# A change to a kernel

A Trainium2 kernel in Tile. Each change is traced through the code before it is run; then its result is given, and at the end why.

## The inputs

From the reference program:

~~~python
D_MODEL = 1024
BATCH = 1
SEQ = 256
DEPTH = 4
N_MIXERS = 3
HEAD_DIM = 64
RMS_EPS = 1e-6
NSA_HEADS = 16
NSA_GROUPS = 4
NSA_REP = NSA_HEADS // NSA_GROUPS
NSA_KV = NSA_GROUPS * HEAD_DIM
CMP_BLOCK = 32
CMP_STRIDE = 16
CMP_HIDDEN = 256
SLC_BLOCK = 64
SLC_TOPK = 16
WINDOW = 512
WIN_QBLOCK = 128
NSA_Q_CHUNK = 64
NSA_IN = NSA_HEADS * HEAD_DIM + 6 * NSA_KV + 3 * NSA_HEADS
NSA_SPLITS = [NSA_HEADS * HEAD_DIM + i * NSA_KV for i in range(7)]
MOBA_HEADS = 16
MOBA_BLOCK = 256
MOBA_TOPK = 3
MOBA_Q_CHUNK = 32
CONV_WIDTH = 3
D_FF = -(-8 * D_MODEL // (3 * 256)) * 256
kernel_name = "hybrid_nsa_moba_shortconv_trunk"
_drawn_inputs = setup_inputs
def setup_inputs(seed: int = 0) -> dict:
    key = jax.random.key(seed)
    ks = jax.random.split(key, 20)
    f32 = jnp.float32
    n_a = (DEPTH + 2) // 3
    n_b = (DEPTH + 1) // 3
    n_c = DEPTH // 3
    def w(k, shape, fan_in):
        return jax.random.normal(k, shape, f32) * (fan_in ** -0.5)
    def gain(k, shape):
        return 1.0 + 0.02 * jax.random.normal(k, shape, f32)
    return {
        "x": jax.random.normal(ks[0], (BATCH, SEQ, D_MODEL), f32),
        "norm_mix": gain(ks[1], (DEPTH, D_MODEL)),
        "norm_ffn": gain(ks[2], (DEPTH, D_MODEL)),
        "norm_final": gain(ks[3], (D_MODEL,)),
        "ffn_w_gate": w(ks[4], (DEPTH, D_MODEL, D_FF), D_MODEL),
        "ffn_w_up": w(ks[5], (DEPTH, D_MODEL, D_FF), D_MODEL),
        "ffn_w_down": w(ks[6], (DEPTH, D_FF, D_MODEL), D_FF),
        "nsa_w_in": w(ks[7], (n_a, D_MODEL, NSA_IN), D_MODEL),
        "nsa_w_out": w(ks[8], (n_a, NSA_HEADS * HEAD_DIM, D_MODEL), NSA_HEADS * HEAD_DIM),
        "nsa_cmp_pos_k": 0.1 * jax.random.normal(ks[9], (n_a, CMP_BLOCK, HEAD_DIM), f32),
        "nsa_cmp_pos_v": 0.1 * jax.random.normal(ks[10], (n_a, CMP_BLOCK, HEAD_DIM), f32),
        "nsa_cmp_k_w1": w(ks[11], (n_a, CMP_BLOCK * HEAD_DIM, CMP_HIDDEN), CMP_BLOCK * HEAD_DIM),
        "nsa_cmp_k_w2": w(ks[12], (n_a, CMP_HIDDEN, HEAD_DIM), CMP_HIDDEN),
        "nsa_cmp_v_w1": w(ks[13], (n_a, CMP_BLOCK * HEAD_DIM, CMP_HIDDEN), CMP_BLOCK * HEAD_DIM),
        "nsa_cmp_v_w2": w(ks[14], (n_a, CMP_HIDDEN, HEAD_DIM), CMP_HIDDEN),
        "moba_w_in": w(ks[15], (n_b, D_MODEL, 3 * MOBA_HEADS * HEAD_DIM), D_MODEL),
        "moba_w_out": w(ks[16], (n_b, MOBA_HEADS * HEAD_DIM, D_MODEL), MOBA_HEADS * HEAD_DIM),
        "conv_w_in": w(ks[17], (n_c, D_MODEL, 3 * D_MODEL), D_MODEL),
        "conv_w": w(ks[18], (n_c, CONV_WIDTH, D_MODEL), CONV_WIDTH),
        "conv_w_out": w(ks[19], (n_c, D_MODEL, D_MODEL), D_MODEL),
    }
def setup_inputs(seed=0):
    import zlib
    import numpy as np
    out = dict(_drawn_inputs(seed))
    spreads = {}
    factors = {'norm_final': 3.001, 'nsa_cmp_pos_k': 6.399}
    for name, (base, spread) in spreads.items():
        noise = np.random.default_rng([zlib.crc32(name.encode()), seed]).standard_normal(out[name].shape)
        drawn = base * np.exp(spread * noise) if base else spread * noise
        out[name] = __import__('jax').numpy.asarray(drawn.astype(out[name].dtype))
    for name, factor in factors.items():
        out[name] = (out[name] * factor).astype(out[name].dtype)
    return out
~~~

## The kernel

This version passes the check below.

~~~python
from contextlib import ExitStack
import numpy as np
import concourse.bass as bass
import concourse.tile as tile
from concourse import mybir
from concourse.masks import make_identity
F32 = mybir.dt.float32
F32R = mybir.dt.float32r
AF = mybir.ActivationFunctionType
OP = mybir.AluOpType
AX = mybir.AxisListType
PSUM = bass.MemoryType.PSUM
P = 128
D = 1024
S = 256
KT = D // P
NT = S // P
DFF = 2816
FT = DFF // P
DH = 64
EPS = 1e-6
QSCALE = 0.125
NEG = -3.0e38
PART = 8
LAYERS = range(4)
AHEAD = 5
RAW_BUFS = 4
W_BUFS = 5
PR_BUFS = 4
FF_BUFS = 24
ROW_BUFS = 7
PT_BUFS = 5
PS_BUFS = {"A": 4, "B": 3, "C": 1}
NSA_ORDER = ("A K0 q K3 F q F K1 F q F E G K2 q C c0 s D q s T t0 V q s T P q P s T P q T s "
             "c1 s P T t1 s P T s P T P T P").split()
MOBA_ORDER = ("V0 k k V1 q q k k s s q q T s k q s P T k T P q s P T q q P T k s T k s P s P T T P P").split()
LO = {"V": "vp", "q": "vp", "nsa_out": "p", "moba_out": "vvvp", "G": "vvp", "K": "vp", "A": "vp", "moba_q": "p", "moba_V": "vp", "moba_k": "vvvp"}
HI = {"q": "aav", "A": "aav", "G": "aav", "K": "av", "nsa_out": "a", "moba_out": "v", "moba_k": "avv", "moba_V": "aav", "moba_q": "avv", "V": "a"}
OUT_BANKS = "AAAB"
CMP_BANK = "B"
GELU = "vector"
CONE = "vector"
NPAIR = 8
NCMP = 15
TANH_C = 0.7978845608028654
class Kernel:
    def __init__(self, ctx, tc, ap):
        self.tc, self.nc, self.ap = tc, tc.nc, ap
        self.const = ctx.enter_context(tc.tile_pool(name="const", bufs=1))
        self.wp = ctx.enter_context(tc.tile_pool(name="wp", bufs=3))
        self.work = ctx.enter_context(tc.tile_pool(name="work", bufs=2))
        self.ps = ctx.enter_context(tc.tile_pool(name="ps", bufs=2, space=PSUM))
        self.pos = 0
        self.raw = {}
        self.parts = {}
        self.nblk = ap["w"].shape[0]
        self.names = [step for step, name, _, c in stream()
                      for _ in range(len(c) // P * (FT if name == "ffn_w_down" else 4 if step == "F" else KT))][::PART]
        self.n = 0
    def uid(self, s):
        self.n += 1
        return f"{s}_{self.n}"
    def sb(self, shape, tag, dt=F32, bufs=2):
        return self.work.tile(shape, dt, tag=tag, name=self.uid(tag), bufs=bufs)
    def ff(self, shape, dt=F32R):
        return self.work.tile(shape, dt, tag="ff", name=self.uid("ff"), bufs=FF_BUFS)
    def row(self):
        return self.sb([P, S], "row", bufs=ROW_BUFS)
    def bank(self, tag):
        return self.ps.tile([P, 512], F32, tag=tag, name=self.uid("ps" + tag), bufs=PS_BUFS[tag])
    def load_part(self, q, cut=1):
        t = self.wp.tile([P, PART * P], F32, tag="raw", name=f"raw{q}", bufs=RAW_BUFS)
        n = PART * P // cut
        for i in range(cut):
            self.nc.sync.dma_start(t[:, i * n:(i + 1) * n], self.ap["w"][q, :, i * n:(i + 1) * n])
        self.raw[q] = t
    def split_part(self, q):
        nc = self.nc
        if self.names[q] == "F":
            t = self.wp.tile([P, PART * P], F32, tag="whi", name=f"wf{q}", bufs=W_BUFS)
            nc.sync.dma_start(t, self.ap["w"][q])
            self.parts[q] = (t, t)
            return
        if q not in self.raw:
            self.load_part(q)
        src = self.raw.pop(q)
        hi = self.wp.tile([P, PART * P], F32R, tag="whi", name=f"whi{q}", bufs=W_BUFS)
        lo = self.wp.tile([P, PART * P], F32R, tag="wlo", name=f"wlo{q}", bufs=W_BUFS)
        lo_eng, hi_eng = (e.get(self.names[q], d) for e, d in ((LO, "v"), (HI, "a")))
        eng = {"p": nc.gpsimd, "v": nc.vector}[lo_eng[q % len(lo_eng)]]
        copy = {"a": nc.scalar.copy, "v": nc.vector.tensor_copy}[hi_eng[q % len(hi_eng)]]
        n = PART * P // (2 if q < 4 else 1)
        for o in range(0, PART * P, n):
            c = slice(o, o + n)
            copy(hi[:, c], src[:, c])
            eng.tensor_tensor(out=lo[:, c], in0=src[:, c], in1=hi[:, c].bitcast(F32), op=OP.subtract)
        self.parts[q] = (hi, lo)
    def take(self, n=1):
        q, o = divmod(self.pos, PART)
        assert o + n <= PART
        for x in range(q, min(q + AHEAD, self.nblk)):
            if x not in self.parts:
                self.split_part(x)
        self.pos += n
        hi, lo = self.parts[q]
        return hi[:, o * P:(o + n) * P], lo[:, o * P:(o + n) * P]
    def mm3(self, out, wt, act, first, last):
        mm = self.nc.tensor.matmul
        mm(out, wt[0], act[0], start=first, stop=False)
        mm(out, wt[0], act[1], start=False, stop=False)
        mm(out, wt[1], act[0], start=False, stop=last)
    def group(self, outs, acts):
        n = len(acts)
        for k, a in enumerate(acts):
            if k == n - 1 and self.sums is None:
                self.rms_sums()
            for o in outs:
                self.mm3(o, self.take(), (a[:, 0, :], a[:, 1, :]), k == 0, k == n - 1)
    def split(self, dst, src):
        self.nc.scalar.copy(dst[:, 0], src)
        self.nc.vector.tensor_tensor(out=dst[:, 1], in0=src, in1=dst[:, 0].bitcast(F32), op=OP.subtract)
    def prep(self, k, norm):
        nc = self.nc
        h = self.h[k]
        g = self.gain[:, norm, k:k + 1]
        if k == 0:
            self.at = [None] * KT
            self.scaled_rows = []
            self.ssq = None
        if norm < 8:
            a = self.work.tile([P, 2, S], F32R, tag="at", name=self.uid("at"), bufs=8)
            nc.vector.tensor_scalar(a[:, 0, :], h, g, None, op0=OP.mult)
            nc.vector.scalar_tensor_tensor(a[:, 1, :], h, g, a[:, 0, :].bitcast(F32), op0=OP.mult, op1=OP.subtract)
            self.at[k] = a
        else:
            hg = self.row()
            nc.vector.tensor_scalar(hg, h, g, None, op0=OP.mult)
            self.scaled_rows.append(hg)
        if k == 0:
            self.ssq = self.sb([P, S], "ssq", bufs=1)
            nc.scalar.activation(self.ssq, h, AF.Square)
            return
        sq = self.row()
        nc.scalar.activation(sq, h, AF.Square)
        if k < KT - 1:
            nc.gpsimd.tensor_tensor(out=self.ssq, in0=self.ssq, in1=sq, op=OP.add)
        else:
            self.sq = sq
    def turn_rows(self, k):
        if k == 0:
            self.turned = [[self.bank(c) for _ in range(NT)] for c in "AB"]
        for t in range(NT):
            c = slice(k % 4 * P, (k % 4 + 1) * P)
            self.nc.tensor.transpose(self.turned[k // 4][t][:, c], self.scaled_rows[k][:, t * P:(t + 1) * P],
                                     self.ident)
    def rms_sums(self):
        nc = self.nc
        pt = self.sums = self.bank("C" if self.norm == 8 else "B")
        for t in range(NT):
            c = slice(t * P, (t + 1) * P)
            nc.tensor.matmul(pt[:, t:t + 1], self.ssq[:, c], self.ones, start=True, stop=False)
            nc.tensor.matmul(pt[:, t:t + 1], self.sq[:, c], self.ones, start=False, stop=True)
    def rms_tokens(self):
        nc = self.nc
        v = self.sb([P, NT], "var")
        nc.vector.tensor_scalar(v, self.sums[:, :NT], 1.0 / D, EPS, op0=OP.mult, op1=OP.add)
        self.rstd = self.sb([P, NT], "rstd")
        nc.gpsimd.tensor_tensor(out=self.rstd, in0=v, in1=self.mhalf, op=OP.pow)
    def rms_rows(self):
        nc = self.nc
        pb = self.bank("B")
        for t in range(NT):
            nc.tensor.transpose(pb[:, t * P:(t + 1) * P], self.rstd[:, t:t + 1].to_broadcast([P, P]), self.ident)
        self.rb = self.sb([P, S], "rb", bufs=1)
        nc.vector.tensor_copy(self.rb, pb[:, :S])
    def begin(self, norm):
        self.norm, self.sums, self.rstd, self.rb = norm, None, None, None
        self.late = []
        return self.at
    def project(self, puts, at):
        ps = [self.bank("AABB"[i])[:, :S] for i in range(len(puts))]
        self.group(ps, at)
        self.late += zip(puts, ps)
        if self.rstd is None:
            self.rms_tokens()
            return
        if self.rb is None:
            self.rms_rows()
        for put, p in self.late:
            put(p)
        self.late = []
    def out_proj(self, acts, norm):
        m = 0
        for n in (4, 1, 1, 1, 1):
            ps = [self.bank(OUT_BANKS[i])[:, :S] for i in range(n)]
            self.group(ps, acts)
            for i, p in enumerate(ps):
                h = self.h[m + i]
                self.nc.vector.tensor_tensor(out=h, in0=p, in1=h, op=OP.add)
            for i in range(n):
                self.prep(m + i, norm)
            if norm == 8:
                for k in range(max(m - 4, 0), m + n - 4):
                    self.turn_rows(k)
            m += n
    def ffn(self, norm):
        nc = self.nc
        hs, at = [], self.begin(norm)
        def act(gu):
            sg, hf = self.row(), self.row()
            nc.scalar.activation(sg, gu[:, 0, :], AF.Silu)
            nc.vector.tensor_tensor(out=hf, in0=sg, in1=gu[:, 1, :], op=OP.mult)
            h2 = self.ff([P, 2, S])
            self.split(h2, hf)
            hs.append(h2)
        def products():
            p = self.bank("A").rearrange("p (a s) -> p a s", a=2)
            self.group([p[:, 0, :]], at)
            self.group([p[:, 1, :]], at)
            return p
        ps = [self.bank(c)[:, :S] for c in "AABB"]
        self.group(ps, at)
        self.rms_tokens()
        p = products()
        self.rms_rows()
        for f in range(2):
            gu = self.sb([P, 2, S], "gu")
            for i in range(2):
                nc.vector.tensor_tensor(out=gu[:, i, :], in0=ps[2 * f + i], in1=self.rb, op=OP.mult)
            act(gu)
        for f in range(2, FT):
            p = p if f == 2 else products()
            gu = self.sb([P, 2, S], "gu")
            nc.vector.tensor_tensor(out=gu, in0=p, in1=self.rb[:, None, :].to_broadcast([P, 2, S]), op=OP.mult)
            act(gu)
        self.out_proj(hs, norm + 1)
    def scaled(self, p):
        f = self.row()
        self.nc.vector.tensor_tensor(out=f, in0=p, in1=self.rb, op=OP.mult)
        return f
    def values(self, at, put):
        ws = [self.take(4) for _ in range(KT)]
        ps = [self.bank("A") for _ in range(NT)]
        mm = self.nc.tensor.matmul
        for k, a in enumerate(at):
            if k == KT - 1 and self.sums is None:
                self.rms_sums()
            for t, p in enumerate(ps):
                s = slice(t * P, (t + 1) * P)
                mm(p, a[:, 0, s], ws[k][0], start=(k == 0), stop=False)
                mm(p, a[:, 0, s], ws[k][1], start=False, stop=False)
                mm(p, a[:, 1, s], ws[k][0], start=False, stop=(k == KT - 1))
        if self.rstd is None:
            self.rms_tokens()
        for t, p in enumerate(ps):
            put(t, p)
    def softmax(self, cols, gates):
        nc = self.nc
        pr = self.sb([P, 3 * S], "pr", bufs=PR_BUFS)
        mn = self.sb([P, 4], "mn", bufs=3)
        den = self.sb([P, 4], "den", bufs=3)
        rc = self.sb([P, 4], "rc", bufs=3)
        for j, (src, c) in enumerate(cols):
            n = c.stop - c.start
            nc.vector.tensor_tensor_reduce(pr[:, c], src, self.mask[:, S - n:], -QSCALE, 3.0e38, OP.add, OP.min,
                                           mn[:, j:j + 1])
        for j, (src, c) in enumerate(cols):
            nc.scalar.activation(pr[:, c], pr[:, c], AF.Exp, bias=mn[:, j:j + 1],
                                 scale=-1.0, accum_out=den[:, j:j + 1])
        nc.vector.reciprocal(rc, den)
        for j, (src, c) in enumerate(cols):
            nc.gpsimd.tensor_scalar(pr[:, c], pr[:, c], rc[:, j:j + 1], gates[j], op0=OP.mult, op1=OP.mult)
        return pr
    def steps(self, order, does):
        n = {}
        for step in order:
            k = step[0]
            n[k] = int(step[1:]) if step[1:] else n.get(k, -1) + 1
            does[k](n[k])
    def put_keys(self, dst, p):
        nc = self.nc
        f = self.scaled(p)
        for i in range(2):
            r = slice(i * DH, (i + 1) * DH)
            nc.scalar.copy(dst[r, 0, i, :], f[r])
            nc.vector.tensor_tensor(out=dst[r, 1, i, :], in0=f[r], in1=dst[r, 0, i, :].bitcast(F32), op=OP.subtract)
    def pad_keys(self):
        for kt in self.keys:
            for a in range(2):
                self.nc.gpsimd.memset(kt[(1 - a) * DH:(2 - a) * DH, :, a, :].bitcast(F32), 0.0)
    def moba(self, norm):
        nc, at = self.nc, self.begin(norm)
        mm = nc.tensor.matmul
        v = [[], []]
        def put_values(t, p):
            r = self.rstd[:, t:t + 1]
            for c in range(2):
                x = self.ff([P, 2, S])
                src = p[:, c * S:(c + 1) * S]
                nc.scalar.activation(x[:, 0, :], src, AF.Identity, scale=r)
                nc.vector.scalar_tensor_tensor(x[:, 1, :], src, r, x[:, 0, :].bitcast(F32), op0=OP.mult,
                                               op1=OP.subtract)
                v[t].append(x)
        qs, outs, prs, pend = [], [], [], []
        def project_k(p):
            self.project([lambda x: self.put_keys(self.keys[p % 4], x)], at)
        def project_q(p):
            q = self.ff([P, 2, S])
            self.project([lambda x: self.split(q, self.scaled(x))], at)
            qs.append(q)
        def scores(p):
            q, kt = qs[p], self.keys[p % 4]
            s = []
            for t in range(NT):
                n = (t + 1) * P
                o = self.bank("A")[:, :2 * n].rearrange("p (a s) -> p a s", a=2)
                c = slice(t * P, (t + 1) * P)
                mm(o, q[:, 0, c], kt[:, 0, :, :n], start=True, stop=False)
                mm(o, q[:, 1, c], kt[:, 0, :, :n], start=False, stop=False)
                mm(o, q[:, 0, c], kt[:, 1, :, :n], start=False, stop=True)
                s.append(o)
            cols = [(s[t][:, i], slice((t + i) * S if t else i * P, (t + i + 1) * S if t else (i + 1) * P))
                    for t in range(NT) for i in range(2)]
            prs.append(self.softmax(cols, [1.0] * 4))
        def turn(p):
            pr = prs[p]
            b0, b1 = self.bank("B"), self.bank("B")
            for i in range(2):
                nc.tensor.transpose(b0[:, i * S:i * S + P], pr[:, i * P:(i + 1) * P], self.ident)
                o = (1 + i) * S
                nc.tensor.transpose(b0[:, i * S + P:(i + 1) * S], pr[:, o:o + P], self.ident)
                nc.tensor.transpose(b1[:, i * P:(i + 1) * P], pr[:, o + P:o + S], self.ident)
            t0 = self.sb([P, 2, 512], "pt", F32R, bufs=PT_BUFS)
            t1 = self.sb([P, 2, S], "pt", F32R, bufs=PT_BUFS)
            self.split(t0, b0)
            self.split(t1, b1[:, :S])
            pend.append((t0, t1))
        def weigh(p):
            t0, t1 = pend[p]
            o = self.bank("C")
            c = slice((p % 2) * P, (p % 2 + 1) * P)
            v0, v1 = ([v[t][p // 2][:, i, c] for i in range(2)] for t in range(2))
            self.mm3(o, v0, (t0[:, 0], t0[:, 1]), True, False)
            x = [t1[:, i].rearrange("p (a s) -> p a s", a=2) for i in range(2)]
            self.mm3(o.rearrange("p (a s) -> p a s", a=2)[:, :, P:], v1, x, False, True)
            d = self.ff([P, 2, S])
            for i in range(2):
                r = slice(i * DH, (i + 1) * DH)
                src = o[r, i * S:(i + 1) * S]
                nc.scalar.copy(d[r, 0, :], src)
                nc.vector.tensor_tensor(out=d[r, 1, :], in0=src, in1=d[r, 0, :].bitcast(F32), op=OP.subtract)
            outs.append(d)
        self.steps(MOBA_ORDER, {"V": lambda _: self.values(at, put_values), "k": project_k, "q": project_q,
                                "s": scores, "T": turn, "P": weigh})
        self.out_proj(outs, norm + 1)
    def nsa(self, j, norm):
        nc, at = self.nc, self.begin(norm)
        mm = nc.tensor.matmul
        w2 = self.sb([P, 2, 2, P], "w2", bufs=1)
        nc.sync.dma_start(w2, self.ap["w2"][j])
        pos = self.sb([P, 2, 16], "pos", bufs=1)
        nc.sync.dma_start(pos, self.ap["cpos"][j])
        xs = [self.sb([P, 656], "pt", bufs=PT_BUFS) for _ in range(2)]
        for a in range(2):
            nc.gpsimd.memset(xs[a][:, 512:], 0.0)
            x = xs[a][:, 512:640].rearrange("p (r c) -> p r c", c=16)
            for i in range(2):
                nc.vector.tensor_copy(x[:, :, i], pos[:, a, 8 * i:8 * i + 8])
        def put_raw(a, gp):
            def put(p):
                f = self.scaled(p)
                for i in range(2):
                    src = f[i * DH:(i + 1) * DH].rearrange("p (c r i) -> p i r c", i=2, r=8)
                    o = (2 * gp + i) * P
                    dst = xs[a][:, o:o + P].rearrange("p (r c) -> p r c", c=16)
                    nc.vector.tensor_copy(dst[:DH], src[:, 0])
                    nc.scalar.copy(dst[DH:], src[:, 1])
            return put
        def project_raw(_):
            self.project([put_raw(a, gp) for a in range(2) for gp in range(2)], at)
        def put_keys(b, gp):
            def put(p):
                f = self.scaled(p)
                for i in range(2):
                    kk = self.keys[2 * gp + i]
                    r, o = slice(i * DH, (i + 1) * DH), slice((1 - i) * DH, (2 - i) * DH)
                    nc.scalar.copy(kk[r, 0, b, :], f[r])
                    nc.scalar.copy(kk[o, 0, b, :], f[r])
                    for eng, d in ((nc.vector, r), (nc.gpsimd, o)):
                        eng.tensor_tensor(out=kk[d, 1, b, :], in0=f[r], in1=kk[r, 0, b, :].bitcast(F32),
                                          op=OP.subtract)
            return put
        gates = self.sb([P, NT, 48], "gates", bufs=1)
        def put_gates(p):
            f = self.scaled(p)
            pg = self.bank("B")
            for t in range(NT):
                nc.tensor.transpose(pg[:, t * P:(t + 1) * P], f[:, t * P:(t + 1) * P], self.ident)
            nc.scalar.activation(gates, pg[:, :S].rearrange("p (t c) -> p t c", t=NT)[:, :, 80:], AF.Exp, scale=-1.0)
            nc.vector.tensor_scalar(gates, gates, 1.0, None, op0=OP.add)
            nc.vector.reciprocal(gates, gates)
        qs = []
        def project_q(_):
            q = self.ff([P, 2, S])
            def put(p):
                f = self.scaled(p)
                for i in range(2):
                    r, o = slice(i * DH, (i + 1) * DH), slice((1 - i) * DH, (2 - i) * DH)
                    nc.scalar.copy(q[r, i, :], f[r])
                    nc.vector.tensor_tensor(out=q[o, i, :], in0=f[r], in1=q[r, i, :].bitcast(F32), op=OP.subtract)
            self.project([put], at)
            qs.append(q)
        hidden, vc, zk = [], [], self.zk
        pc = []
        def compress(n):
            if n == 0:
                pc.append(self.bank("B")[:, :320].rearrange("p (n c) -> p n c", n=4))
            for jj in range(4 * n, 4 * n + 4):
                w = self.take(4)[0]
                for i in range(4):
                    a, hf = divmod(i, 2)
                    x = xs[a]
                    src = bass.AP(tensor=x.tensor, offset=x.offset + jj % 8 * 16 + jj // 8,
                                  ap=[list(x.ap[0]), [P, 5], [1, 16]])
                    mm(pc[0][:, 2 * hf + a], w[:, i * P:(i + 1) * P], src, start=(jj == 0 and i == 0),
                       stop=(jj == 15), skip_group_check=True)
        def activate(_):
            eng = getattr(nc, GELU)
            p4 = pc[0]
            pb = self.sb([P, 4], "pb", bufs=1)
            nc.vector.tensor_copy(pb, p4[:, :, 64])
            x, ht = self.row(), self.row()
            x4 = x.rearrange("p (n c) -> p n c", n=4)
            nc.vector.tensor_tensor(out=x4, in0=p4[:, :, :64], in1=pb[:, :, None].to_broadcast([P, 4, DH]), op=OP.add)
            nc.scalar.activation(ht, x, AF.Square)
            eng.tensor_scalar(ht, ht, 0.044715, 1.0, op0=OP.mult, op1=OP.add)
            eng.tensor_tensor(out=ht, in0=ht, in1=x, op=OP.mult)
            nc.scalar.activation(ht, ht, AF.Tanh, scale=TANH_C)
            eng.tensor_scalar(ht, ht, 1.0, 0.5, op0=OP.add, op1=OP.mult)
            eng.tensor_tensor(out=x, in0=ht, in1=x, op=OP.mult)
            hidden.append(x.rearrange("p (i c) -> p i c", i=2))
        def compress_keys(_):
            gt = hidden[0]
            pk = self.bank("B")
            for i in range(2):
                mm(pk[:, :DH], w2[:, 0, i, :], gt[:, i, :DH], start=(i == 0), stop=(i == 1))
            src = pk[:, :DH].rearrange("p (g c) -> p g c", g=4)
            nc.scalar.copy(zk[:, :, 112:128], src)
            nc.vector.tensor_tensor(out=zk[:, :, 240:256], in0=src, in1=zk[:, :, 112:128].bitcast(F32), op=OP.subtract)
        def compress_values(_):
            gt = hidden[0]
            pv = self.bank("B")
            reps = []
            for g in range(4):
                rep = self.row().rearrange("p (i a c) -> p i a c", i=2, c=16)
                c = slice(DH + g * 16, DH + g * 16 + 16)
                nc.vector.tensor_copy(rep, gt[:, :, None, c].to_broadcast([P, 2, 8, 16]))
                reps.append(rep)
                x = self.ff([P, 4, P])
                nc.gpsimd.memset(x.bitcast(F32), 0.0)
                vc.append(x)
            for g in range(4):
                for i in range(2):
                    mm(pv[:, g * P:(g + 1) * P], reps[g][:, i].rearrange("p a c -> p (a c)"), w2[:, 1, i, :],
                       start=(i == 0), stop=(i == 1))
            for g in range(4):
                x, o = vc[g], g * P
                for r in range(4):
                    rows = slice(r * 32, (r + 1) * 32)
                    nc.scalar.copy(x[rows, r, :DH], pv[rows, o:o + DH])
                    nc.vector.tensor_tensor(out=x[rows, r, DH:], in0=pv[rows, o + DH:o + P],
                                            in1=x[rows, r, :DH].bitcast(F32), op=OP.subtract)
        ptc = self.sb([P, 4, S], "ptc", F32R, bufs=1)
        phs = []
        def compressed(gp):
            p = self.bank(CMP_BANK)
            for i in range(8):
                q = qs[4 * gp + i // 2][:, i % 2, :]
                for n, c in enumerate((112, 240)):
                    mm(p[:, :S], zk[:, 2 * gp + i // 4, c - 16 * i:c - 16 * i + P], q, start=(i == 0 and n == 0),
                       stop=(i == 7 and n == 1))
            sc = self.row()
            nc.scalar.copy(sc, p[:, :S])
            pq = self.bank(CMP_BANK)
            for t in range(NT):
                nc.tensor.transpose(pq[:, t * P:(t + 1) * P], sc[:, t * P:(t + 1) * P], self.ident)
            pc = self.row()
            p3 = pc.rearrange("p (h c) -> p h c", c=16)
            nc.vector.tensor_tensor(out=pc, in0=pq[:, :S], in1=self.cneg, op=OP.add)
            mx = self.sb([P, 16], "cmx")
            bc = mx[:, :, None].to_broadcast([P, 16, 16])
            nc.vector.tensor_reduce(out=mx, in_=p3, op=OP.max, axis=AX.X)
            nc.vector.tensor_tensor(out=p3, in0=p3, in1=bc, op=OP.subtract)
            nc.scalar.activation(pc, pc, AF.Exp, scale=QSCALE)
            getattr(nc, CONE).tensor_tensor(out=pc, in0=pc, in1=self.cone, op=OP.mult)
            nc.vector.tensor_reduce(out=mx, in_=p3, op=OP.add, axis=AX.X)
            nc.vector.tensor_scalar(mx, mx, 1e-30, None, op0=OP.max)
            nc.vector.reciprocal(mx, mx)
            m2 = mx.rearrange("p (t h) -> p t h", t=NT)
            nc.vector.tensor_tensor(out=m2, in0=m2, in1=gates[:, :, 8 * gp:8 * gp + 8], op=OP.mult)
            nc.vector.tensor_tensor(out=p3, in0=p3, in1=bc, op=OP.mult)
            ph = self.sb([P, 16, 2, 16], "ph", F32R, bufs=1)
            nc.scalar.copy(ph[:, :, 0, :], p3)
            nc.vector.tensor_tensor(out=ph[:, :, 1, :], in0=p3, in1=ph[:, :, 0, :].bitcast(F32), op=OP.subtract)
            phs.append(ph)
        def turn_compressed(gp):
            ph = phs[gp]
            pf = ph.bitcast(F32).rearrange("p (t g r) i c -> p t g (r i c)", t=NT, g=2)
            pt = self.bank(CMP_BANK)
            for g in range(2):
                for t in range(NT):
                    nc.tensor.transpose(pt[:, g * S + t * P:g * S + (t + 1) * P], pf[:, t, g, :], self.ident)
            nc.scalar.copy(ptc[:, 2 * gp:2 * gp + 2, :], pt.rearrange("p (g s) -> p g s", g=2))
        v = [[], []]
        def put_values(t, p):
            r = self.rstd[:, t:t + 1]
            for b in range(2):
                v[t].append([])
                for gp in range(2):
                    x = self.ff([P, 2, 3, DH])
                    o = b * S + gp * P
                    src = p[:, o:o + P].rearrange("p (g d) -> p g d", g=2)
                    nc.scalar.activation(x[:, :, 0::2, :], src[:, :, None, :].to_broadcast([P, 2, 2, DH]),
                                         AF.Identity, scale=r)
                    nc.vector.scalar_tensor_tensor(x[:, :, 1, :], src, r, x[:, :, 0, :].bitcast(F32), op0=OP.mult,
                                                   op1=OP.subtract)
                    v[t][b].append(x.rearrange("p g i d -> p g (i d)"))
        def scores(p):
            kk = self.keys[p // 2]
            s0 = self.bank("A").rearrange("p (i b s) -> p i b s", i=2, b=2)
            s1 = [self.bank("A").rearrange("p (b s) -> p b s", b=2) for _ in range(2)]
            for i in range(2):
                for n in range(2):
                    mm(s0[:, i], qs[p][:, i, :P], kk[:, n, :, :P], start=(n == 0), stop=(n == 1))
            for i in range(2):
                for n in range(2):
                    mm(s1[i], qs[p][:, i, P:], kk[:, n], start=(n == 0), stop=(n == 1))
            prs.append([])
            for i in range(2):
                cols = [(s0[:, i, b], slice(b * P, (b + 1) * P)) for b in range(2)]
                cols += [(s1[i][:, b], slice((1 + b) * S, (2 + b) * S)) for b in range(2)]
                h = 2 * p + i
                g = [gates[:, t, 16 * (b + 1) + h:16 * (b + 1) + h + 1] for t in range(2) for b in range(2)]
                prs[p].append(self.softmax(cols, g))
        prs, pend, outs = [], [], []
        def turn(p):
            b0, b1 = [self.bank("B") for _ in range(2)], self.bank("B")
            for i, pr in enumerate(prs[p]):
                for b in range(2):
                    c = (1 + b) * S
                    nc.tensor.transpose(b0[b][:, i * S:i * S + P], pr[:, b * P:(b + 1) * P], self.ident)
                    nc.tensor.transpose(b0[b][:, i * S + P:(i + 1) * S], pr[:, c:c + P], self.ident)
                    nc.tensor.transpose(b1[:, b * S + i * P:b * S + (i + 1) * P], pr[:, c + P:c + S], self.ident)
            t0 = []
            for b in range(2):
                x = self.sb([P, 2, 512], "pt", F32R, bufs=PT_BUFS)
                self.split(x, b0[b])
                t0.append(x)
            t1 = self.sb([P, 2, 512], "pt", F32R, bufs=PT_BUFS)
            self.split(t1, b1)
            pend.append((t0, t1))
        def weigh(p):
            g, (t0, t1) = p // 2, pend[p]
            o = self.bank("C")
            o3 = o.rearrange("p (i s) -> p i s", i=2)
            for b in range(2):
                for n in range(2):
                    c = slice(n * DH, n * DH + P)
                    mm(o, v[0][b][g // 2][:, g % 2, c], t0[b][:, n], start=(b == 0 and n == 0), stop=False)
            for b in range(2):
                for n in range(2):
                    c = slice(n * DH, n * DH + P)
                    x = t1[:, n, b * S:(b + 1) * S].rearrange("p (i s) -> p i s", i=2)
                    mm(o3[:, :, P:], v[1][b][g // 2][:, g % 2, c], x, start=False, stop=False)
            for i in range(2):
                mm(o3[:, i], vc[g][:, 2 * (p % 2) + i, :], ptc[:, g, :], start=False, stop=(i == 1))
            low = self.sb([P, 2, S], "gu")
            nc.scalar.copy(low[DH:], o3[DH:])
            f = self.row()
            for i in range(2):
                nc.vector.tensor_tensor(out=f[i * DH:(i + 1) * DH], in0=o3[:DH, i], in1=low[DH:, i], op=OP.add)
            d = self.ff([P, 2, S])
            self.split(d, f)
            outs.append(d)
        def project_keys(i):
            self.project([put_keys(i // 2, i % 2)], at)
        self.steps(NSA_ORDER, {
            "A": project_raw, "K": project_keys, "G": lambda _: self.project([put_gates], at),
            "F": compress, "E": activate, "C": compress_keys, "D": compress_values, "q": project_q,
            "c": compressed, "s": scores,
            "V": lambda _: self.values(at, put_values), "t": turn_compressed, "T": turn, "P": weigh})
        self.out_proj(outs, norm + 1)
    def conv(self, norm):
        nc, at = self.nc, self.begin(norm)
        outs = []
        def puts(c):
            cg, y = self.row(), self.row()
            zt = self.sb([P, 2 * S], "gu")
            nc.gpsimd.memset(zt[:, :2], 0.0)
            z = zt[:, 2:S + 2]
            def put_c(x):
                nc.vector.tensor_tensor(out=cg, in0=x, in1=self.rb, op=OP.mult)
                nc.gpsimd.tensor_tensor(out=cg, in0=cg, in1=self.rb, op=OP.mult)
            def put_u(x):
                nc.vector.tensor_tensor(out=z, in0=x, in1=cg, op=OP.mult)
                cw = self.cw
                nc.vector.tensor_scalar(y, z, cw[:, c, 2:3], None, op0=OP.mult)
                nc.vector.scalar_tensor_tensor(y, zt[:, 1:S + 1], cw[:, c, 1:2], y, op0=OP.mult, op1=OP.add)
                nc.vector.scalar_tensor_tensor(y, zt[:, 0:S], cw[:, c, 0:1], y, op0=OP.mult, op1=OP.add)
                nc.gpsimd.tensor_tensor(out=y, in0=y, in1=self.rb, op=OP.mult)
            def put_b(x):
                f = self.row()
                nc.vector.tensor_tensor(out=f, in0=x, in1=y, op=OP.mult)
                d = self.ff([P, 2, S])
                self.split(d, f)
                outs.append(d)
            return put_c, put_u, put_b
        for c in range(KT):
            if c == 0:
                self.project(puts(c), at)
            else:
                for put in puts(c):
                    self.project([put], at)
        self.out_proj(outs, norm + 1)
    def run(self):
        nc, const, ap = self.nc, self.const, self.ap
        self.gain = const.tile([P, 9, KT], F32, tag="gain", name="gain")
        nc.scalar.dma_start(self.gain, ap["gain"])
        self.h = []
        x = const.tile([P, KT, S], F32, tag="h", name="h")
        for k in range(KT):
            self.h.append(x[:, k, :])
        n = PART * P // 2
        for k in range(0, KT, 2):
            nc.sync.dma_start(x[:, k:k + 2, :], ap["xt"][:, k:k + 2, :])
            q = k // 4
            if k % 4 == 0:
                self.raw[q] = self.wp.tile([P, PART * P], F32, tag="raw", name=f"raw{q}", bufs=RAW_BUFS)
            c = slice(k % 4 // 2 * n, (k % 4 // 2 + 1) * n)
            nc.sync.dma_start(self.raw[q][:, c], ap["w"][q, :, c])
        for q in range(2, RAW_BUFS):
            self.load_part(q)
        def load(name, shape):
            t = const.tile(shape, F32, tag=name, name=name)
            nc.sync.dma_start(t, ap[name])
            return t
        self.mask = load("mask", [P, S])
        self.cneg = load("cneg", [P, S])
        self.cone = load("cone", [P, S])
        self.cw = load("cw", [P, KT, 3])
        self.ident = const.tile([P, P], F32, tag="ident", name="ident")
        make_identity(nc, self.ident)
        self.ones = const.tile([P, 1], F32, tag="ones", name="ones")
        nc.vector.memset(self.ones, 1.0)
        warm = const.tile([P, 1], F32, tag="warm", name="warm")
        nc.scalar.activation(warm, self.ones, AF.Exp)
        self.mhalf = const.tile([P, NT], F32, tag="mhalf", name="mhalf")
        nc.vector.memset(self.mhalf, -0.5)
        self.keys = [const.tile([P, 2, 2, S], F32R, tag=f"keys{i}", name=f"keys{i}") for i in range(4)]
        self.zk = const.tile([P, 4, 368], F32R, tag="zk", name="zk")
        nc.gpsimd.memset(self.zk.bitcast(F32), 0.0)
        for k in range(KT):
            self.prep(k, 0)
        for i in LAYERS:
            if i % 3 == 0:
                self.nsa(i // 3, 2 * i)
            elif i % 3 == 1:
                self.moba(2 * i)
            else:
                self.conv(2 * i)
            if i == 0:
                self.pad_keys()
            self.ffn(2 * i + 1)
        self.begin(8)
        for k in range(4, KT - 1):
            self.turn_rows(k)
        self.rms_sums()
        self.turn_rows(KT - 1)
        self.rms_tokens()
        for t in range(NT):
            for hf in range(2):
                o = self.ff([P, 512], F32)
                src, r = self.turned[hf][t], self.rstd[:, t:t + 1]
                if hf:
                    nc.scalar.activation(o, src, AF.Identity, scale=r)
                else:
                    nc.vector.tensor_scalar(o, src, r, None, op0=OP.mult)
                nc.sync.dma_start(ap["out"][t * P:(t + 1) * P, hf * 512:(hf + 1) * 512], o)
        assert self.pos == self.nblk * PART
def wide_tiles(w, cols):
    k, n = w.shape[0] // P, len(cols) // P
    return w[:, cols].reshape(k, P, n, P).transpose(0, 2, 1, 3).reshape(k * n, P, P)
def stream():
    r = lambda a, n: np.arange(a, a + n)
    out = lambda w, j, step: [(step, w, j, r(0, 512))] + [(step, w, j, r(m * P, P)) for m in range(4, KT)]
    s = []
    for i in LAYERS:
        j = i // 3
        n = {}
        if i % 3 == 0:
            for step in NSA_ORDER:
                k = step[0]
                n[k] = m = int(step[1:]) if step[1:] else n.get(k, -1) + 1
                cols = {"A": r(1024, 512), "K": r(1536 + m // 2 * 512 + m % 2 * P, P), "G": r(2480, P),
                        "V": np.concatenate([r(1792, 256), r(2304, 256)]), "q": r(m * P, P)}.get(k)
                if k == "F":
                    s.append((k, "nsa_cmp_w1", j, r(m * 512, 512)))
                elif cols is not None:
                    s.append((k, "nsa_w_in", j, cols))
            s += out("nsa_w_out", j, "nsa_out")
        elif i % 3 == 1:
            for step in MOBA_ORDER:
                k = step[0]
                n[k] = m = int(step[1:]) if step[1:] else n.get(k, -1) + 1
                cols = {"V": r(2048 + m * 512, 512), "k": r(1024 + m * P, P), "q": r(m * P, P)}.get(k)
                if cols is not None:
                    s.append(("moba_" + k, "moba_w_in", j, cols))
            s += out("moba_w_out", j, "moba_out")
        else:
            s.append(("conv", "conv_w_in", j, np.concatenate([r(b, P) for b in (1024, 2048, 0)])))
            for c in range(1, KT):
                s += [("conv", "conv_w_in", j, r(b + c * P, P)) for b in (1024, 2048, 0)]
            s += out("conv_w_out", j, "conv_out")
        s.append(("ffn", "ffn_gate_up", i, np.concatenate([r(c, P) for c in (0, DFF, P, DFF + P)])))
        for f in range(2, FT):
            s += [("ffn", "ffn_gate_up", i, r(b + f * P, P)) for b in (0, DFF)]
        s += out("ffn_w_down", i, "down")
    return s
def tiles(x):
    x = dict(x)
    x["ffn_gate_up"] = np.concatenate([x["ffn_w_gate"], x["ffn_w_up"]], axis=2)
    x["nsa_cmp_w1"] = np.concatenate([x["nsa_cmp_k_w1"], x["nsa_cmp_v_w1"]], axis=2)
    ts = []
    for step, name, j, c in stream():
        w = x[name][j]
        ts.append(wide_tiles(w[c], np.arange(512)) if step == "F" else wide_tiles(w, c))
    t = np.concatenate(ts)
    assert t.shape[0] % PART == 0
    return np.ascontiguousarray(t.reshape(-1, PART, P, P).transpose(0, 2, 1, 3)).reshape(-1, P, PART * P)
def layout(x):
    t = np.arange(S)
    own = np.where(np.arange(P)[:, None] >= np.arange(P)[None, :], 0.0, NEG)
    mask = np.concatenate([np.zeros((P, P)), own], axis=1).astype(np.float32)
    ends = np.arange(16) * 16 + 31
    ok = (ends[None, :] <= t[:, None]) & (np.arange(16) < NCMP)[None, :]
    ok = np.broadcast_to(ok.reshape(NT, P, 1, 16), (NT, P, 8, 16)).transpose(1, 0, 2, 3).reshape(P, S)
    gain = np.concatenate([np.stack([x["norm_mix"], x["norm_ffn"]], axis=1).reshape(8, D), x["norm_final"][None]])
    w2k = np.stack([x["nsa_cmp_k_w2"], x["nsa_cmp_k_w2"]], axis=2).reshape(2, 2, P, P)
    w2v = np.stack([x["nsa_cmp_v_w2"], x["nsa_cmp_v_w2"]], axis=2).reshape(2, 2, P, P)
    cpos = np.stack([x["nsa_cmp_pos_k"], x["nsa_cmp_pos_v"]], axis=1)
    return {
        "w": tiles(x),
        "xt": x["x"][0].T.reshape(KT, P, S).transpose(1, 0, 2),
        "gain": gain.reshape(9, KT, P).transpose(2, 0, 1),
        "mask": mask,
        "cneg": np.where(ok, 0.0, NEG).astype(np.float32),
        "cone": ok.astype(np.float32),
        "w2": np.stack([w2k, w2v], axis=1).transpose(0, 3, 1, 2, 4),
        "cpos": cpos.reshape(2, 2, 16, 2, DH).transpose(0, 3, 4, 1, 2).reshape(2, P, 2, 16),
        "cw": x["conv_w"][0].reshape(3, KT, P).transpose(2, 1, 0),
    }
def kernel(**inputs):
    import concourse.bacc as bacc
    from concourse.bass_utils import run_bass_kernel_spmd
    nc = bacc.Bacc("TRN2", target_bir_lowering=False, num_devices=1)
    arrays, ap = {}, {}
    for name, a in layout({k: np.asarray(v) for k, v in inputs.items()}).items():
        a = np.ascontiguousarray(a)
        arrays[f"in_{name}"] = a
        ap[name] = nc.dram_tensor(f"in_{name}", a.shape, mybir.dt.from_np(a.dtype), kind="ExternalInput").ap()
    ap["out"] = nc.dram_tensor("out", (S, D), F32, kind="ExternalOutput").ap()
    with tile.TileContext(nc) as tc, ExitStack() as ctx:
        Kernel(ctx, tc, ap).run()
    r = run_bass_kernel_spmd(nc, [arrays], core_ids=[0])
    return np.ascontiguousarray(r.results[0]["out"]).reshape(1, S, D)
~~~

## The check

Each version is built for the chip and then run in the instruction-level simulator with its race detector on. The run must end, and the outputs must be finite and agree with the reference within bounds. A version can fail by a data race, a semaphore race, a deadlock, NaN or inf, wrong values, a read of memory that it has not written, or a refusal by the build. The simulator fills memory that was never written with NaN and refuses most reads of bytes that still belong to an earlier tile. Tile gives a tile its slot at its first write; tiles of one tag take their slots in the order in which the code first writes them, while other ready work may be reordered; a deadlock over slots is found when the kernel is built.

## Change 1, to the kernel above

~~~diff
--- before.py
+++ after.py
@@ -109,6 +109,25 @@
         mm(out, wt[0], act[0], start=first, stop=False)
         mm(out, wt[0], act[1], start=False, stop=False)
         mm(out, wt[1], act[0], start=False, stop=last)
+    def group_wide(self, outs, acts):
+        mm = self.nc.tensor.matmul
+        m, n = len(outs), len(acts)
+        todo = [(k, o) for k in range(n) for o in range(m)]
+        while todo:
+            size = min(PART - self.pos % PART, len(todo))
+            run, todo = todo[:size], todo[size:]
+            if run[-1][0] == n - 1 and self.sums is None:
+                self.rms_sums()
+            ws = [self.take() for _ in run]
+            def high(stop):
+                for (k, o), w in zip(run, ws):
+                    mm(outs[o], w[0], acts[k].rearrange("p i s -> p (i s)"), start=(k == 0), stop=stop and k == n - 1)
+            if todo:
+                high(False)
+            for (k, o), w in zip(run, ws):
+                mm(outs[o][:, :S], w[1], acts[k][:, 0, :], start=False, stop=False)
+            if not todo:
+                high(True)
     def group(self, outs, acts):
         n = len(acts)
         for k, a in enumerate(acts):
@@ -192,47 +211,63 @@
     def out_proj(self, acts, norm):
         m = 0
         for n in (4, 1, 1, 1, 1):
-            ps = [self.bank(OUT_BANKS[i])[:, :S] for i in range(n)]
-            self.group(ps, acts)
+            ps = [self.bank(OUT_BANKS[i]) for i in range(n)]
+            self.group_wide(ps, acts)
             for i, p in enumerate(ps):
                 h = self.h[m + i]
-                self.nc.vector.tensor_tensor(out=h, in0=p, in1=h, op=OP.add)
+                self.nc.vector.tensor_tensor(out=h, in0=p[:, :S], in1=h, op=OP.add)
+                self.nc.vector.tensor_tensor(out=h, in0=p[:, S:], in1=h, op=OP.add)
             for i in range(n):
                 self.prep(m + i, norm)
             if norm == 8:
                 for k in range(max(m - 4, 0), m + n - 4):
                     self.turn_rows(k)
             m += n
+    def normed(self, k, norm):
+        nc = self.nc
+        if k % 2 == 0:
+            self.pair = self.sb([P, 2, 2, S], "pt", F32R, bufs=PT_BUFS)
+        a, x = self.pair[:, k % 2], self.row()
+        nc.vector.scalar_tensor_tensor(x, self.h[k], self.gain[:, norm, k:k + 1], self.rb, op0=OP.mult, op1=OP.mult)
+        self.split(a, x)
+        return a
     def ffn(self, norm):
         nc = self.nc
-        hs, at = [], self.begin(norm)
-        def act(gu):
+        hs, at, final = [], self.begin(norm), []
+        def half(dst, p, scale):
+            nc.scalar.copy(dst, p[:, S:])
+            nc.vector.tensor_tensor(out=dst, in0=p[:, :S], in1=dst, op=OP.add)
+            if scale:
+                nc.vector.tensor_tensor(out=dst, in0=dst, in1=self.rb, op=OP.mult)
+        def act(pg, pu, scale):
+            gu = self.sb([P, 2, S], "gu")
             sg, hf = self.row(), self.row()
+            half(gu[:, 0, :], pg, scale)
             nc.scalar.activation(sg, gu[:, 0, :], AF.Silu)
+            half(gu[:, 1, :], pu, scale)
             nc.vector.tensor_tensor(out=hf, in0=sg, in1=gu[:, 1, :], op=OP.mult)
             h2 = self.ff([P, 2, S])
             self.split(h2, hf)
             hs.append(h2)
-        def products():
-            p = self.bank("A").rearrange("p (a s) -> p a s", a=2)
-            self.group([p[:, 0, :]], at)
-            self.group([p[:, 1, :]], at)
+        def products(f, a):
+            p = [self.bank(c) for c in ("AA", "CB", "AA", "AA", "BB")[f - 2 if f < 4 else 2 + f % 3]]
+            for o in p:
+                self.group_wide([o], a)
             return p
-        ps = [self.bank(c)[:, :S] for c in "AABB"]
-        self.group(ps, at)
+        ps = [self.bank(c) for c in "AABB"]
+        self.group_wide(ps, at)
         self.rms_tokens()
-        p = products()
+        p = products(2, at)
         self.rms_rows()
         for f in range(2):
-            gu = self.sb([P, 2, S], "gu")
-            for i in range(2):
-                nc.vector.tensor_tensor(out=gu[:, i, :], in0=ps[2 * f + i], in1=self.rb, op=OP.mult)
-            act(gu)
+            act(ps[2 * f], ps[2 * f + 1], True)
         for f in range(2, FT):
-            p = p if f == 2 else products()
-            gu = self.sb([P, 2, S], "gu")
-            nc.vector.tensor_tensor(out=gu, in0=p, in1=self.rb[:, None, :].to_broadcast([P, 2, S]), op=OP.mult)
-            act(gu)
+            late = f < 7
+            if f > 2:
+                p = products(f, at if late else final)
+            act(*p, late)
+            if len(final) < KT:
+                final += [self.normed(len(final) + i, norm) for i in range(2)]
         self.out_proj(hs, norm + 1)
     def scaled(self, p):
         f = self.row()
~~~

### Trace

1. The hunks, in order.
- New `group_wide`: takes runs of weight tiles of up to 8. The high half multiplies the 512-wide `[hi|lo]` activations, the low half multiplies the first 256 columns only.
- `out_proj`: whole banks from tags A and B, `group_wide`, and two vector adds into `h`.
- New `normed`: `self.pair`, tag "pt", [P,2,2,S] F32R, plus a "row".
- `ffn`: `half`, a new `act`, `products` over banks A, B and C, and `final` in place of `at` from f = 7.

2. Operand shapes. `acts[k].rearrange("p i s -> p (i s)")` on [P,2,256] gives 512 contiguous columns, and `outs[o]` is [P,512] F32, 2 KiB, one bank. This meets the Trainium skill's PSUM rule of at most 512 fp32 columns per matmul. Low writes `outs[o][:, :S]` from `acts[k][:, 0, :]`, 256 columns into 256. Legal.

3. Weight order. `todo` runs k outer, o inner, which is the order of `group` and of `wide_tiles`. `size = min(PART - self.pos % PART, len(todo))` keeps a run inside one part, so the held `ws` refer to one pair `(hi, lo)`. AHEAD = 5 and W_BUFS = 5 are unchanged, and later parts wait only for matmuls issued earlier. This closes.

4. How do the runs fall? Each stream entry before the first `out_proj` is a multiple of 8 tiles: A 32, K, G and q 8 each, F 16, V 32. So `pos % 8 == 0` on entry to `out_proj`.
- n = 4, KT = 8 acts: 32 items in four runs of 8. In run 1 `todo` holds 24, so `high(False)` comes first, with `start=(k == 0)` for k = 0 on outs 0 to 3; then low for k = 0 and 1. Runs 2 and 3 do the same without start.
- Run 4 holds k = 6 and 7 and leaves `todo` empty. Low is issued first with start=False on an open group, then `high(True)`, which stops at k = 7. Correct.

5. The next trip, m = 4, n = 1. There are 8 items and `pos % 8 == 0`, so size = 8 and `run` is the whole group. After `run, todo = todo[:size], todo[size:]`, `todo` is empty.
- `if todo: high(False)` is skipped.
- The eight low matmuls run first, all with `start=False`, into a bank this tile has never written.
- Then `if not todo: high(True)` runs, and its k = 0 matmul carries `start=True`.
Does anything open the group earlier? No: the only `start=(k == 0)` is inside `high`.

6. What the low matmuls meet. The new tile is `self.bank(OUT_BANKS[0])`, tag A, one of four slots whose banks served scores, values and the preceding n = 4 group. The Trainium skill's PSUM page states that a matmul without `first_mm` accumulates where the has_written bit is set and overwrites where it is clear, and that vector or scalar accesses do not change the bits. The last matmuls into any A bank before this wrote their columns and left the bits set. The first low matmul therefore adds to the bytes of the earlier tile: a read of data that the new tile never wrote. The simulator follows these bits and refuses a read of bytes that still belong to an earlier tile.

7. If that read were let through, what follows? `high(True)` at k = 0 clears the bits of the whole bank and overwrites all 512 columns, so the eight low products vanish. The result lacks `w_lo * a_hi` and keeps `w_hi * (a_hi + a_lo)`. It would be finite, with the weights rounded to their F32R part. That leaves wrong values as a second face of the same fault.

8. Is there other evidence that ungrouped accumulation is watched? `compress` is the one place where start=False reaches columns with no start of their own and continues after a sibling's stop, and it alone passes `skip_group_check=True`. `group_wide` does not pass it. Whether that check sits in the build or in the simulator is not in the printed lines.

9. Where else does it recur? In `products`, each `group_wide([o], a)` is 8 items at an aligned position, since the first ffn group is 32 tiles; every gate and up bank from f = 2 has the fault. The down projection has 22 acts: 88 items for n = 4, then 22 each, starting at offsets 0, 6, 4 and 2. Its runs are 8,8,6; 2,8,8,4; 4,8,8,2; 6,8,8. None is a single run, so down is right.

10. Banks in `ffn`. The first four take A2 and B2. `rms_sums` takes the third B inside the last run of that group. `products(2)` takes the other two A banks. `rms_rows` needs a B: the sums bank is free once `rms_tokens` has read it, and that read needs no `rb`. f = 3 uses C and B, f = 4 AA, f = 5 BB, f = 6 AA. Each follows acts already issued, so no slot cycle appears.

11. `normed` and `final`. After f = 2, 3, 4 and 5, `final` holds 2, 4, 6 and 8 entries, and first use is at f = 7. The pairs are 2·2·256·4 = 4096 bytes, the existing size of "pt", and four of five slots are held. `h` is not written until `out_proj`. For f < 7 `half` multiplies by `rb`; later `normed` has already folded it in. The scale is consistent, and the reads follow their writers.

12. `half` and `out_proj` evacuation: each vector instruction takes one PSUM input, and the scalar copy reads PSUM into SBUF. In the two adds, the second waits for the first through Tile's dependency on `h`. This closes.

13. Weighing. The fault is met in the first `out_proj`, at m = 4, on every schedule: accumulation into a bank tile before its group is started. The forecast is that the accumulating read of an earlier tile's bytes is refused. If the simulator does not count that addition as a read, the lost low products show as wrong values; a refusal by a group check is a third possibility.

Verdict before the run: it reads memory that it has not written, or goes out of bounds (chance of passing: 6 in 100).

### Result

The version read memory that it had not written, or went out of bounds.

~~~text
RuntimeError: Attempt to read data for psum tensor psA_289_2027 (id: 92) accessed memory that's potentially conflicting with
  - psA_244_1756 (line 70, 
~~~

## Trying a fix

Step 5 found this fault. The names bear it out: `psA_244` is the last A bank of the final `scores` in `nsa`; 32 names later come four output banks, 277 to 280, then eight `prep` tiles, so `psA_289` is the m = 4 bank, hit by `low` first. The message is cut. `products` has the same single-run order.

~~~diff
--- before.py
+++ after.py
@@ -120,13 +120,12 @@
                 self.rms_sums()
             ws = [self.take() for _ in run]
-            def high(stop):
+            def high(last):
                 for (k, o), w in zip(run, ws):
-                    mm(outs[o], w[0], acts[k].rearrange("p i s -> p (i s)"), start=(k == 0), stop=stop and k == n - 1)
-            if todo:
-                high(False)
+                    if (k == n - 1) == last:
+                        mm(outs[o], w[0], acts[k].rearrange("p i s -> p (i s)"), start=(k == 0), stop=last)
+            high(False)
             for (k, o), w in zip(run, ws):
                 mm(outs[o][:, :S], w[1], acts[k][:, 0, :], start=False, stop=False)
-            if not todo:
-                high(True)
+            high(True)
     def group(self, outs, acts):
         n = len(acts)
~~~

Every run now issues the wide products for k below n - 1, then the low ones, then the wide ones for k = n - 1. With 8 or 22 activations the start at k = 0 precedes every low product in its bank, and the closing product spans all 512 columns. No tile or weight order changes, so space totals stay. The remaining risk is a second fault behind the first, in the new bank rotation or `normed`; the slot counts traced there close. Chance of passing: 88 in 100.

The patched version passed the check.

The run confirms the order that the patch sets; the patched version was not run on a chip. The patch cures the fault: each output gets its first wide product before any low one and keeps its wide closing product. It gives up no part of the change. `products` is mended through the same function. One number of the cause is off: "32 names later come four output banks" should be 33, since 32 names lie between 244 and 277.

## Why change 1 failed

The rule is the PSUM page's of the Trainium skill: without `first_mm`, a set bit means accumulate, so in a group that a `start=True` matmul opens, that matmul has to be issued before the group's other matmuls into the bank. Before the change `mm3` issued the product with `start=first` ahead of the other two, so each group opened itself however its weight tiles were cut.

On a chip nothing refuses: `high(True)` at k = 0 clears the bits and overwrites, losing the low products in single-run groups. Not run there.

The trace in hindsight. The forecast was right. Steps 5 and 6 decided it, and the message's tensor is the bank that step 5 named, by the `uid` count.
Step 6 holds for all four A banks: the slot here came from an `s1` bank, 512 columns set, and the other three were last written by the `n = 4` group, whose 512-column products also leave the bits set.
The result settles step 13's order: the accumulating read is refused before wrong values or a group check. The recurrence in `products` (step 9) goes with the same repair. The pass of the patched version agrees with steps 10 to 12, which found no second fault in the banks, `normed` or the evacuation.

To carry over. When a change reorders the matmuls of an accumulation group that is cut into runs, trace every way the runs can fall, the group that fits in one run included, and check that the `start=True` matmul that opens each group is issued before that group's `start=False` ones into the bank.
